# A change to a kernel

A Trainium2 kernel in raw Bass. Each change is traced through the code before it is run; then its result is given, and at the end why.

## The inputs

From the reference program:

~~~python
D_MODEL = 1024
BATCH = 1
SEQ = 512
DEPTH = 1
DEC_BATCH = 8
DEC_SEQ = 1
PAST_LEN = 4096
PAGE_SIZE = 128
MLSTM_HEADS = 4
MLSTM_WIDTH = D_MODEL
MLSTM_HEAD_DIM = MLSTM_WIDTH // MLSTM_HEADS
CHUNK = 128
S5_WIDTH = D_MODEL // 2
S5_GROUP = 16
S5_GROUPS = S5_WIDTH // S5_GROUP
S5_STATE = 64
D_FF = -(-(8 * D_MODEL) // (3 * 256)) * 256
P_TOTAL = 4 * MLSTM_WIDTH + 2 * MLSTM_HEADS + S5_WIDTH + 2 * D_MODEL
EPS = 1e-6
kernel_name = "mlstm_s5_gated_hybrid_step"
~~~

The reference program's inputs, by name, type and shape:

~~~text
x_prompt: float32 [1, 512, 1024]
x_sample: float32 [8, 1, 1024]
state_mlstm_C: float32 [1, 8, 4, 256, 256]
state_mlstm_n: float32 [1, 8, 4, 256]
state_mlstm_m: float32 [1, 8, 4]
state_s5_re: float32 [1, 8, 32, 64]
state_s5_im: float32 [1, 8, 32, 64]
norm_mix_g: float32 [1, 1024]
w_in: float32 [1, 1024, 6664]
b_in: float32 [1, 6664]
mlstm_norm_g: float32 [1, 1024]
w_a: float32 [1, 1024, 1024]
s5_A_re: float32 [1, 32, 64]
s5_A_im: float32 [1, 32, 64]
s5_log_dt: float32 [1, 32]
s5_B_re: float32 [1, 32, 64, 16]
s5_B_im: float32 [1, 32, 64, 16]
s5_C_re: float32 [1, 32, 16, 64]
s5_C_im: float32 [1, 32, 16, 64]
s5_D: float32 [1, 512]
w_glu: float32 [1, 512, 512]
b_glu: float32 [1, 512]
w_b: float32 [1, 512, 1024]
w_out: float32 [1, 1024, 1024]
norm_ffn_g: float32 [1, 1024]
w_ff1: float32 [1, 1024, 2816]
w_ff3: float32 [1, 1024, 2816]
w_ff2: float32 [1, 2816, 1024]
norm_final_g: float32 [1024]
~~~

## The kernel

This version passes the check below. Parts that the changes do not touch are left out, as marked.

~~~python
from contextlib import ExitStack
import concourse.bass as bass
from concourse import mybir
F32 = mybir.dt.float32
F32R = mybir.dt.float32r
ALU = mybir.AluOpType
ACT = mybir.ActivationFunctionType
P = 128
D = 1024
KC = D // P
SEQ, NS = 512, 8
T = SEQ + NS
HALVES = ((0, 256), (256, 264))
H, DH = 4, 256
NE = DH // P
SC = SEQ // P
# ... lines 17 to 23 left out
RING = 3
EPS = 1e-6
N_GATES = 0
N_MIX = 1
PER_HEAD = 9
# ... lines 29 to 67 left out
    def plus(self, k):
        return At(self.static + k, self.coef, self.i)
# ... lines 70 to 87 left out
        self.eng, self.sem, self.n, self.base, self.coef, self.i = eng, sem, 0, 0, 0, None
# ... lines 89 to 93 left out
    def add(self, ins):
        ins.then_inc(self.sem, 1)
        self.n += 1
    def settle(self):
        self.eng.wait_ge(self.sem, self.n if self.i is None else self.coef * self.i + self.n)
    def do(self, ins):
        self.add(ins)
        self.settle()
def build(nc, wst, xt, small, apar, vbias, c0, y_o, cp_o, mp_o, s5p_o, cs_o, ns_o, ms_o, s5s_o):
    v_scr = nc.dram_tensor("v_scratch", (NS, DH), F32, kind="Internal").ap()
    mb_scr = nc.dram_tensor("max_scratch", (H, 2, SEQ), F32, kind="Internal").ap()
    ha_scr = nc.dram_tensor("heads_scratch", (P, KC - NE, T), F32, kind="Internal").ap()
    ctx = ExitStack()
    with ctx:
        def sem(name):
            return ctx.enter_context(nc.semaphore(name))
        cursor = [-(-nc.sbuf_base // 64) * 64]
        def sb(name, shape, dt=F32, at=None, pad=0):
            n = 4
            for d in shape[1:]:
                n *= d
            if at is not None:
                assert at + n <= nc.sbuf_usable_end
                return nc.alloc_sbuf_tensor_at(name, shape, dt, offset=at)
            t = nc.alloc_sbuf_tensor_at(name, shape, dt, offset=cursor[0])
            cursor[0] += -(-(n + pad) // 64) * 64
            return t
# ... lines 121 to 143 left out
        MB = sb("max_rows", [P, 2, SEQ])
# ... lines 145 to 150 left out
        S = sb("s5_state", [P, 2, PAIRS, NCOL])
# ... lines 152 to 155 left out
        vS = sb("v_samples", [P, DH], pad=1536)
        s5p = sb("s5_prompt_out", [P, 2, 16])
        at_wt = cursor[0]
        Wt = sb("attn_weights", [P, SC, SEQ])
        KS = sb("k_scaled", [P, SC, DH])
        V = sb("V", [P, SC, DH + 1], pad=256)
        assert cursor[0] - at_wt >= 4 * KC * T
# ... lines 163 to 171 stand in the diff
        spl = sb("sample_small", [P, 5, NE * NS])
        st = sb("s5_sample_tmp", [P, 2, 2 * PAIRS * NS])
        wk4 = sb("wk_columns", [P, SC])
        m_out = sb("m_out", [H, 1 + NS])
        dn = sb("den_columns", [P, SC])
        sq4 = sb("square_sums", [P, SC])
        a_tile = sb("abar_tile", [P, 2, 3, 64 + PAIRS])
        at_cs = cursor[0]
        CS = sb("c_samples", [P, NS, NE, DH])
# ... lines 181 to 185 left out
        vB = sb("v_spread", [P, NS, DH], at=at_wt)
        def tokens_of(h):
            flat = BA[:].rearrange("p k c n -> p (k c n)") if h == H - 1 else kT[:].rearrange("p e t -> p (e t)")[:, 0:SC * DH]
            return flat.rearrange("p (i e) -> p i e", i=SC)
# ... lines 190 to 197 left out
        def hpv(name):
            return hp[:, :, HP[name][0]:HP[name][1]]
        ident = smv("ident")
# ... lines 201 to 205 left out
        gt = [sb(f"gate_tmp{k}", [H, T], at=at_wt + 4 * T * k) for k in range(5)]
# ... lines 207 to 209 left out
        par = sb("a_params", [P, 3, 272], at=at_os)
        tp = [sb(f"s5_setup{k}", [P, 272], at=at_os + 3328 + 1088 * k) for k in range(7)]
        tb = [sb(f"bbar_tmp{k}", [P, 512], at=at_ba + 2048 * k) for k in range(4)]
        tb2 = [sb(f"bbar_tmp_b{k}", [P, 512], at=at_vb + 2048 * k) for k in range(4)]
        sel = sb("sel_rows", [H, H, P], at=at_wt + 4 * T * 5 + 2048)
        r24 = sb("sample_gates", [H, 24], at=at_wt + 4 * T * 5 + 4096)
        av = gt[2][:, 0:SEQ]
# ... lines 217 to 247 left out
        G = ctx.enter_context(nc.psum_tensor("G", [P, 4, 512], F32))
        Q = ctx.enter_context(nc.psum_tensor("Q", [P, 4, 512], F32))
        A, B = 0, 2
        def gate_tile(g, m):
            return SG[:, 2 * m + g, :] if m < 2 else (t1, t2)[g][:]
        def gate_pair(g, m):
            return B if g == 0 or m >= 3 else A
        def mix_pair(g, m):
            return A if g == 1 or m >= 3 else B
# ... lines 257 to 260 left out
        unit_done = sem("unit_done")
# ... lines 262 to 264 left out
        consts, rows_in, fexp, fln, gates_ready = sem("consts"), sem("rows_in"), sem("fexp"), sem("fln"), sem("gates_ready")
        r24_raw, r24_ready, cols_done, cols_used = sem("r24_raw"), sem("r24_ready"), sem("cols_done"), sem("cols_used")
        s5_dt, s5_arg, s5_mag, s5_ang, s5_trig = sem("s5_dt"), sem("s5_arg"), sem("s5_mag"), sem("s5_ang"), sem("s5_trig")
        s5_den, s5_rden, s5_params = sem("s5_den"), sem("s5_rden"), sem("s5_params")
        pow_ready, f_ready, bbar_ready = sem("pow_ready"), sem("f_ready"), sem("bbar_ready")
        dve_own, act_own, pool_own = sem("dve_own"), sem("act_own"), sem("pool_own")
        u_ready, k0_ready, k1_ready, q0_ready, q1_ready = (sem(n) for n in ("u_ready", "k0_ready", "k1_ready", "q0_ready", "q1_ready"))
        built_ba, baq_act, uq_ready = sem("built_ba"), sem("baq_act"), sem("uq_ready")
        built, ca_built, ca_ready = sem("built"), sem("ca_built"), sem("ca_ready")
        conv_done, conv_used = sem("conv_done"), sem("conv_used")
        x_done = sem("x_done")
# ... lines 276 to 282 stand in the diff
        squared, norm_root, hn_ready, ht_done = sem("squared"), sem("norm_root"), sem("hn_ready"), sem("ht_done")
        kt_done, ks_ready, c_done, co_ready = sem("kt_done"), sem("ks_ready"), sem("c_done"), sem("co_ready")
        y_done, y_raw, ys_ready = sem("y_done"), sem("y_raw"), sem("ys_ready")
        c_in, vs_out, vb_spread, c_scaled, c_new = sem("c_in"), sem("vs_out"), sem("vb_spread"), sem("c_scaled"), sem("c_new")
# ... lines 287 to 301 left out
        def bcast(ap, axis, shape):
            return ap.unsqueeze(axis).broadcast_to(shape)
# ... lines 304 to 326 left out
        def _(act):
# ... lines 328 to 332 left out
            def after(n):
                act.wait_ge(unit_done, n.val(1, 1))
# ... lines 335 to 339 left out
            for k in range(KC):
                act.wait_ge(x_in[k // 2], 16)
                act.activation(x_sq[:, k, :], X[:, k, :], ACT.Square).then_inc(sq_ready, 1)
                if k == 1:
                    act.wait_ge(par_in, 16)
                    act.activation(par[:, 2, :], par[:, 2, :], ACT.Exp).then_inc(s5_dt, 1)
            act.wait_ge(s5_arg, 1)
            act.activation(tp[0][:], tp[0][:], ACT.Exp).then_inc(s5_mag, 1)
# ... lines 348 to 351 left out
            for half, (c0_, w) in enumerate(HALVES):
                act.wait_ge(sq_summed, half + 1)
                act.activation(rx[:, c0_:c0_ + w], Q[:, 2 + half, 0:w], ACT.Sqrt, bias=eps[:, 0:1], scale=1.0 / D).then_inc(rx_root, 1)
# ... lines 355 to 357 left out
            for half, (c0_, w) in enumerate(HALVES):
                for k in range(KC):
                    act.wait_ge(xg_ready, KC * half + k + 1)
                    copy(HH[:, k, c0_:c0_ + w], xg[k % 2][:, c0_:c0_ + w]).then_inc(hh_ready, 1)
                if half == 0:
                    act.wait_ge(s5_ang, 1)
                    act.activation(tp[4][:], tp[1][:], ACT.Sin).then_inc(s5_trig, 1)
                    act.activation(tp[5][:], tp[3][:], ACT.Sin, bias=half_pi[:, 0:1], scale=-1.0).then_inc(s5_trig, 1)
# ... lines 366 to 369 left out
            for half in range(2):
                act.activation(ub[:, 32 * half:32 * half + 32, :], G[:, B + half, 0:256].rearrange("p (b t) -> p b t", t=L),
                               ACT.Identity, bias=par_of(0, "bias")[:, 0:1])
            act.activation(YS[:, 0, SEQ:T], G[:, B + 1, 256:264], ACT.Identity, bias=par_of(0, "bias")[:, 0:1]).then_inc(u_ready, 1)
            after(At(2))
            act.wait_ge(rows_in, 1)
            act.activation(gt[2][:], gt[2][:], ACT.Exp, scale=-1.0).then_inc(fexp, 1)
            act.wait_ge(fexp, 1)
            act.activation(gt[2][:], gt[2][:], ACT.Ln, bias=1.0).then_inc(fln, 1)
            def take_q(e):
                lo, hi = (G[:, B, 0:256], G[:, B + 1, 0:264]) if e == 0 else (Q[:, 0, 0:256], Q[:, 1, 0:264])
                bias = par_of(0, "bias")[:, 3 + e:4 + e]
                act.wait_ge(unit_done, N_MIX + 4 + e)
                act.activation(qT[:, e, 0:256], lo, ACT.Identity, bias=bias)
                act.activation(qT[:, e, 256:T], hi, ACT.Identity, bias=bias).then_inc((q0_ready, q1_ready)[e], 1)
            after(At(N_MIX + 2))
            after(At(N_MIX + 3))
# ... lines 387 to 397 stand in the diff
                    act.wait_ge(mix_raw, m)
                t, pair, bias = gate_tile(g, m), gate_pair(g, m), b_merge[:, 2 * m + g:2 * m + g + 1]
                act.activation(t[:, 0:256], G[:, pair, 0:256], ACT.Sigmoid, bias=bias)
                act.activation(t[:, 256:T], G[:, pair + 1, 0:264], ACT.Sigmoid, bias=bias).then_inc(gate_ready, 1)
                high(At(gate_at(g, m) + RING))
            def glu(m):
                if m % 2 == 1:
                    after(At(AT_GLU + m // 2))
                else:
                    act.wait_ge(glu_sig, m // 2 + 1)
# ... lines 408 to 413 stand in the diff
            def body(h):
                n = At(N_MIX + PER_HEAD * h)
                def spread(q):
                    for jj in range(PAIRS):
                        for g in range(2):
                            last = copy(BAQ[32 * q:32 * q + 32, jj, :, :, 64 * g:64 * g + 64], step_rows(jj, q),
                                        scale=parity[32 * jj:32 * jj + 32, g:g + 1])
                    return last
                def pad_ca():
                    act.wait_ge(ca_built, h + 1)
                    for g in range(2):
                        r = slice(64 * g, 64 * g + 64)
# ... lines 426 to 428 left out
                def scale_cs():
                    act.wait_ge(c_in, 16 * h + 16)
                    for b in range(NS):
                        last = copy(CS[:, b, :, :], CS[:, b, :, :], scale=par_of(h, "samp")[:, b:b + 1])
                    last.then_inc(c_scaled, 1)
                if h >= 1:
                    act.wait_ge(built_ba, h + 1)
                    act.wait_ge(x_done, h)
# ... lines 437 to 442 stand in the diff
                else:
                    act.wait_ge(ha_ready, h)
                    act.wait_ge(mb_in, 16 * h)
                if h == 0:
                    act.activation(hpv("ecol"), hpv("ecol"), ACT.Exp, scale=-1.0).then_inc(ecol_ready, 1)
                for j in range(SC):
# ... lines 449 to 460 stand in the diff
                    act.wait_ge(vs_out, 16 * h + 16)
                    act.wait_ge(num_done, h + 1)
                    act.dma_start(vB[:].rearrange("p b e -> p (b e)"), v_scr.rearrange("b e -> (b e)").partition_broadcast(P)).then_inc(vb_spread, 16)
                if h == 0:
                    scale_cs()
                act.wait_ge(unit_done, n.val(1, 8))
                act.activation(oS[:, 0, 0:256], G[:, B, 0:256], ACT.Sigmoid, bias=par_of(h, "bias")[:, 5:6])
                act.activation(oS[:, 0, 256:T], G[:, B + 1, 0:264], ACT.Sigmoid, bias=par_of(h, "bias")[:, 5:6]).then_inc(o0_ready, 1)
                high(n.plus(7 + RING))
                if h == 0:
                    act.wait_ge(built_ba, 1)
                    act.wait_ge(bbar_ready, 1)
                    spread(0)
                    spread(1).then_inc(baq_act, 1)
# ... lines 475 to 482 left out
                for j in range(SC):
                    last = copy(KS[:, j, :], G[:, B + j // 2, 256 * (j % 2):256 * (j % 2) + 256], scale=wk4[:, j:j + 1])
                last.then_inc(ks_ready, 1)
                act.wait_ge(unit_done, n.val(1, 9))
                act.activation(oS[:, 1, 0:256], G[:, A, 0:256], ACT.Sigmoid, bias=par_of(h, "bias")[:, 6:7])
                act.activation(oS[:, 1, 256:T], G[:, A + 1, 0:264], ACT.Sigmoid, bias=par_of(h, "bias")[:, 6:7]).then_inc(o1_ready, 1)
# ... lines 489 to 499 left out
                for d in range(NE):
                    last = copy(CO[:, d, :], G[:, A + d, 0:DH + 1])
                last.then_inc(co_ready, 1)
                act.wait_ge(conv_done, h + 1)
                for jj in range(PAIRS):
                    for q in range(4):
                        last = copy(KZ[32 * q:32 * q + 32, jj, q:L, :],
                                    Q[32 * jj:32 * jj + 32, 3, 0:32 * (L - q)].rearrange("p (d c) -> p d c", c=32))
                last.then_inc(conv_used, 1)
                def root_of_norm():
                    act.wait_ge(squared, h + 1)
                    act.activation(sq4[:], sq4[:], ACT.Sqrt, bias=eps[:, 0:1], scale=1.0 / DH).then_inc(norm_root, 1)
                act.wait_ge(num_used, h + 1)
                for i in range(SC):
# ... lines 514 to 524 left out
                copy(emt[:], Q[:, 2, :]).then_inc(r_ready, 1)
# ... lines 526 to 541 left out
                act.activation(rs, Q[:, 2, 0:NS], ACT.Sqrt, bias=eps[:, 0:1], scale=1.0 / DH).then_inc(rms_root, 1)
                if h == H - 1:
                    root_of_norm()
                elif h >= 1:
# ... lines 546 to 551 stand in the diff
            act.wait_ge(small_out, 80)
            act.wait_ge(ha_in, 16)
            for k in range(KC - NE):
# ... lines 555 to 588 left out
            act.activation(fr[:, 0:256], Q[:, 2, 0:256], ACT.Sqrt, bias=eps[:, 0:1], scale=1.0 / D)
            act.activation(fr[:, 256:T], Q[:, 3, 0:264], ACT.Sqrt, bias=eps[:, 0:1], scale=1.0 / D).then_inc(fr_root, 1)
# ... lines 591 to 606 left out
            act.activation(fr[:, 256:T], Q[:, 3, 0:264], ACT.Sqrt, bias=eps[:, 0:1], scale=1.0 / D).then_inc(fin_root, 1)
# ... lines 608 to 612 left out
        def _(pool):
# ... lines 614 to 617 left out
            def add(o, a, b):
                own.do(tt(o, a, b, ALU.add))
# ... lines 620 to 640 left out
            def form_f():
# ... lines 642 to 651 left out
                tt(t[2], t[5], t[2], ALU.mult).then_inc(f_ready, 1)
                pool.wait_ge(f_ready, 1)
# ... lines 654 to 739 left out
            def spread_uq(h):
                pool.wait_ge(u_ready, h + 1)
                ut = YS[:, h, 0:SEQ].rearrange("p (h q b) -> p h q b", h=2, q=4)
                for jj in range(PAIRS):
                    r = slice(32 * jj, 32 * jj + 32)
# ... lines 745 to 750 left out
                pool.wait_ge(uq_ready, h + 1)
            guards = [0]
            def guard(s, value):
# ... lines 754 to 761 stand in the diff
                guard(exp_ready, h + 1)
                for j in range(SC):
# ... lines 764 to 768 left out
                if h < H - 1:
                    pool.dma_start(MB[:, 0, :], mb_scr[h + 1, 0].partition_broadcast(P)).then_inc(mb_in, 16)
            def body(h):
# ... lines 772 to 775 left out
                    pool.wait_ge(conv_done, h)
                build_bp(h)
# ... lines 778 to 785 stand in the diff
                    build_ba(h + 1)
                    pool.wait_ge(built_ba, h + 2)
                    pool.wait_ge(ca_ready, h + 1)
                    build_ca(h + 1)
                guard(co_ready, h + 1)
                pool.dma_start(cp_o[h:h + 1].rearrange("a p n -> (a p) n"), CO[:].rearrange("p a b -> p (a b)")).then_inc(co_out, 16)
                guard(c_new, h + 1)
                guard(smp_done, h + 1)
                pool.dma_start(cs_o[h:h + 1].rearrange("a p n -> (a p) n"), CS[:].rearrange("p a b c -> p (a b c)")).then_inc(cs_out, 16)
                if h < H - 1:
                    guard(cs_out, 16 * h + 16)
                    load_cs(h + 1)
                    pool.wait_ge(uq_used, h + 1)
                    spread_uq(h + 1)
# ... lines 800 to 806 stand in the diff
            mul(t[6], ai, ai)
            tt(t[2], t[2], t[6], ALU.add).then_inc(s5_den, 1)
# ... lines 809 to 819 left out
            guard(qn_ready, H)
# ... lines 821 to 823 left out
            guard(s5s_ready, H)
            pool.dma_start(s5s_o, s0).then_inc(small_out, 16)
            guard(scanned, H)
            pool.dma_start(s5p_o, s5p[:]).then_inc(small_out, 16)
            guard(ha_out, 16 * (H - 1))
            guard(cs_out, 16 * H)
            pool.dma_start(HAf[:], ha_scr).then_inc(ha_in, 16)
            guard(co_out, 16 * H).then_inc(stores_done, 1)
# ... lines 832 to 835 left out
        def _(dve):
            own = Order(dve, dve_own)
            tt, ts, stt = dve.tensor_tensor, dve.tensor_scalar, dve.scalar_tensor_tensor
            def low(n):
                dve.wait_ge(w_hi, n.val(1, 1))
                tt(WL[n.slot()][:], raw[n.slot()][:], WH[n.slot()][:].bitcast(F32), ALU.subtract).then_inc(w_lo, 1)
            def done(n):
                dve.wait_ge(unit_done, n.val(1, 1))
# ... lines 844 to 847 left out
            def take_u(h):
                n = At(N_MIX + PER_HEAD * h)
                done(n)
# ... lines 851 to 854 left out
                ts(YS[:, h, SEQ:T], G[:, B + 1, 256:264], par_of(h, "bias")[:, 0:1], None, ALU.add).then_inc(u_ready, 1)
                low(n.plus(RING))
            def k_or_q(h, j):
                n = At(N_MIX + PER_HEAD * h)
                dst, e, pair, ready = ((kT, 0, A, k0_ready), (kT, 1, B, k1_ready), (qT, 0, A, q0_ready), (qT, 1, B, q1_ready))[j]
                src = G
                if h == 0:
                    src, pair = Q, 2 * j
                done(n.plus(1 + j))
                bias = par_of(h, "bias")[:, 1 + j:2 + j]
# ... lines 865 to 901 left out
            def invert(half):
                c0_, w = HALVES[half]
                dve.wait_ge(rx_root, half + 1)
                own.do(dve.reciprocal(rx[:, c0_:c0_ + w], rx[:, c0_:c0_ + w]))
            def h_low(i):
                k, (c0_, w) = i % KC, HALVES[i // KC]
                dve.wait_ge(hh_ready, i + 1)
                tt(HL[:, k, c0_:c0_ + w], xg[k % 2][:, c0_:c0_ + w], HH[:, k, c0_:c0_ + w].bitcast(F32), ALU.subtract).then_inc(hl_ready, 1)
            invert(0)
            dve.wait_ge(gb_in, 16)
            for i in range(2 * KC):
# ... lines 913 to 921 left out
                stt(xg[k % 2][:, c0_:c0_ + w], X[:, k, c0_:c0_ + w], g_mix[:, k:k + 1], rx[:, c0_:c0_ + w], ALU.mult, ALU.mult).then_inc(xg_ready, 1)
# ... lines 923 to 943 left out
            low(At(N_MIX + RING))
# ... lines 945 to 947 left out
            done(At(0))
            bg = smv("b_gate")
            ig, fg, ab, lf, cum, mx = gt[0], gt[1], gt[2], gt[3], gt[4], gt[1]
            for c0_, w in HALVES:
                bank = A + (c0_ > 0)
                own.add(ts(ig[:, c0_:c0_ + w], G[0:4, bank, 0:w], bg[0:4, 0:1], None, ALU.add))
                own.add(ts(fg[:, c0_:c0_ + w], G[32:36, bank, 0:w], bg[32:36, 1:2], None, ALU.add))
# ... lines 955 to 959 left out
            low(At(N_MIX + 3 + RING))
            dve.wait_ge(fln, 1)
            own.do(tt(lf[:], lf[:], gt[2][:], ALU.subtract))
            own.do(dve.tensor_tensor_scan(cum[:, 0:SEQ], on4[:, 0:SEQ], lf[:, 0:SEQ], 0.0, ALU.mult, ALU.add))
            own.do(tt(av, ig[:, 0:SEQ], cum[:, 0:SEQ], ALU.subtract))
            own.do(dve.tensor_tensor_scan(mx[:, 0:SEQ], av, av, 0.0, ALU.max, ALU.max))
            own.add(dve.tensor_copy(MB[32:36, 0, :], mx[:, 0:SEQ]))
            own.do(tt(cum[:, 0:SEQ], cum[:, 0:SEQ], mx[:, 0:SEQ], ALU.add))
            own.add(dve.tensor_copy(m_out[:, 0:1], cum[:, SEQ - 1:SEQ]))
            own.do(tt(r24[:, 0:8], lf[:, SEQ:T], smv("m0")[0:4, :], ALU.add))
            own.do(tt(m_out[:, 1:1 + NS], r24[:, 0:8], ig[:, SEQ:T], ALU.max))
            own.add(tt(r24[:, 8:16], ig[:, SEQ:T], m_out[:, 1:1 + NS], ALU.subtract))
            own.add(ts(r24[:, 16:24], m_out[:, 1:1 + NS], -1.0, None, ALU.mult))
            own.do(tt(r24[:, 0:8], r24[:, 0:8], m_out[:, 1:1 + NS], ALU.subtract))
            own.do(dve.tensor_copy(sel[:], bcast(ident[0:H, 0:H], 2, [H, H, P])))
            credit(r24_raw)
            low(At(N_MIX + 4 + RING))
            dve.wait_ge(f_ready, 1)
# ... lines 978 to 980 left out
            fre, fim = (bcast(x[:, 256:272], 2, [P, 16, 32]) for x in (tp[6], tp[2]))
# ... lines 982 to 984 left out
            own.do(tt(v3(tb2[3][:]), v3(br), fim, ALU.mult))
            own.add(tt(br, tb2[0][:], tb2[1][:], ALU.subtract))
# ... lines 987 to 995 stand in the diff
                dve.wait_ge(yh_ready, m + 1)
                tt(YL[:, m, :], YS[:, m, :], YH[:, m, :].bitcast(F32), ALU.subtract).then_inc(yl_ready, 1)
            def body(h):
                n = At(N_MIX + PER_HEAD * h)
                samp = par_of(h, "samp")
                kw, t8, qn, de, rc = (spl[:, x, :].rearrange("p (d b) -> p d b", d=NE) for x in range(5))
# ... lines 1002 to 1018 stand in the diff
                dve.wait_ge(scores_done, h + 1)
                for j in range(SC):
                    w = SEQ - P * j
                    q_bank, q_off = (j, 0) if j < 2 else (2, 256 * (j - 2))
                    last = tt(Wt[:, j, P * j:SEQ], Q[:, q_bank, q_off:q_off + w], Wt[:, j, P * j:SEQ], ALU.mult)
# ... lines 1024 to 1029 stand in the diff
                own.do(tt(n_i, t8, kw, ALU.add))
                tt(qn, n_i, qT[:, :, SEQ:T], ALU.mult).then_inc(qn_ready, 1)
                if h == 0:
# ... lines 1033 to 1039 left out
                done(n.plus(7))
                low(n.plus(7 + RING))
                dve.wait_ge(num_done, h + 1)
                own.do(dve.tensor_copy(dn[:], Q[:, :, DH]))
# ... lines 1044 to 1046 left out
                own.do(tt(dn[:], dn[:], par_of(h, "ecol"), ALU.max))
# ... lines 1048 to 1050 left out
                if h == H - 1:
                    dve.wait_ge(baq_act, H)
                for i in range(SC):
                    last = ts(HT[:, i, :], Q[:, i, 0:DH], dn[:, i:i + 1], None, ALU.mult)
                    if i < SC - 1:
                        own.add(last)
                last.then_inc(num_used, 1)
                def scale_tokens():
                    dve.wait_ge(norm_root, h + 1)
                    own.do(dve.reciprocal(sq4[:], sq4[:]))
                    for i in range(SC):
                        last = ts(HT[:, i, :], HT[:, i, :], sq4[:, i:i + 1], None, ALU.mult)
                        if i < SC - 1:
                            own.add(last)
                    last.then_inc(hn_ready, 1)
                def take_tokens():
# ... lines 1067 to 1070 left out
                    for e in range(NE):
                        own.add(stt(HO[:, e, 0:SEQ], Q[:, norm_bank(h, e), :], par_of(h, "norm_g")[:, e:e + 1], oS[:, e, 0:SEQ], ALU.mult, ALU.mult))
# ... lines 1073 to 1199 left out
            for m in range(KC):
                for g in range(2):
                    t, pair = gate_tile(g, m), mix_pair(g, m)
# ... lines 1203 to 1208 left out
                    tt(t[:, 256:T], t[:, 256:T], G[:, pair + 1, 0:264], ALU.mult).then_inc(mix_used, 1)
# ... lines 1210 to 1221 left out
            for m, n in steps(dve, KC, 1, 3, N_OUT):
                done(n)
                mm = bass.ds(m.val(), 1)
                bank = 2 * ((m.static + 1) % 3)
                src = [(G if bank < 4 else Q)[:, (bank + h) % 4:(bank + h) % 4 + 1, 0:w] for h, (_, w) in enumerate(HALVES)]
                tt(X1[:, mm, 0:256], X1[:, mm, 0:256], src[0], ALU.add).then_inc(x1_half, 1)
                tt(X1[:, mm, 256:T], X1[:, mm, 256:T], src[1], ALU.add).then_inc(x1_ready, 1)
                dve.wait_ge(xfl_ready, m.val(1, 1))
                dve.tensor_copy(cur_b[:, 0:1], g_ffn[:, mm]).then_inc(curb, 1)
# ... lines 1231 to 1233 left out
                ts(xs[0][:], X1[:, mm, :].squeeze(1), cur_b[:, 0:1], None, ALU.mult).then_inc(xs_ready, 1)
# ... lines 1235 to 1239 left out
                tt(HL[:, mm, :], xs[0][:].unsqueeze(1), HH[:, mm, :].bitcast(F32), ALU.subtract).then_inc(xfl_ready, 1)
# ... lines 1241 to 1246 left out
            for f, n in steps(dve, F_TILES, 2, 3, N_FF):
# ... lines 1248 to 1250 left out
                tt(ff_a[0][:, 256:T], G[:, A + 1, 0:264], fr[:, 256:T], ALU.mult).then_inc(ffa_ready, 1)
# ... lines 1252 to 1265 left out
            for m, n in steps(dve, KC, 3, 2, N_DOWN, loops=3):
# ... lines 1267 to 1271 left out
                mm = bass.ds(m.val(), 1)
                pair = A if m.static % 2 == 0 else B
                tt(X1[:, mm, 0:256], X1[:, mm, 0:256], G[:, pair:pair + 1, 0:256], ALU.add).then_inc(x1_half, 1)
                tt(X1[:, mm, 256:T], X1[:, mm, 256:T], G[:, pair + 1:pair + 2, 0:264], ALU.add).then_inc(x2_ready, 1)
# ... lines 1276 to 1284 left out
        def _(pe):
            mm = pe.matmul
            def tiles(pair):
                t = G if pair < 4 else Q
                return [t[:, pair % 4, 0:256], t[:, pair % 4 + 1, 0:264]]
# ... lines 1290 to 1300 left out
            def unit(n, hi, lo, pair, cols=range(KC), **kw):
                pe.wait_ge(w_lo, n.val(1, 1))
                last = product(n.slot(), hi, lo, tiles(pair), cols, **kw)
                last.then_inc(unit_done, 1)
            for p in range(4):
                pe.wait_ge(sq_added, p + 1)
                for half, (c0_, w) in enumerate(HALVES):
                    last = mm(Q[:, 2 + half, 0:w], ones[:], x_sq[:, 2 * p, c0_:c0_ + w], start=p == 0, stop=p == 3)
                    if p == 3:
                        last.then_inc(sq_summed, 1)
            for half, (c0_, w) in enumerate(HALVES):
                c = slice(c0_, c0_ + w)
                for k in range(KC):
                    pe.wait_ge(hl_ready, KC * half + k + 1)
                    if half == 0 and k == 0:
                        pe.wait_ge(w_lo, 1)
                    wc = slice(P * k, P * k + 64)
                    for t, (wt, h) in enumerate(((WH, HH), (WH, HL), (WL, HH))):
                        last = mm(G[0:64, A + half, 0:w], wt[0][:, wc], h[:, k, c], start=k == 0 and t == 0, stop=k == KC - 1 and t == 2)
                    for u, out in ((1, G[:, B + half, 0:w]),) + (((2, Q[:, half, 0:w]),) if half == 0 else ()):
                        if half == 0 and k == 0:
                            pe.wait_ge(w_hi, u + 1)
                        for t, h in enumerate((HH, HL)):
                            mm(out, WH[u][:, P * k:P * k + P], h[:, k, c], start=k == 0 and t == 0, stop=False)
                if half == 1:
                    last.then_inc(unit_done, 1)
                pe.wait_ge(w_lo, 2)
                for k in range(KC):
                    last = mm(G[:, B + half, 0:w], WL[1][:, P * k:P * k + P], HH[:, k, c], start=False, stop=k == KC - 1)
                if half == 1:
                    last.then_inc(unit_done, 1)
                    for k in range(KC):
                        for t, h in enumerate((HH, HL)):
                            mm(Q[:, 1, 0:w], WH[2][:, P * k:P * k + P], h[:, k, c], start=k == 0 and t == 0, stop=False)
                pe.wait_ge(w_lo, 3)
                for k in range(KC):
                    last = mm(Q[:, half, 0:w], WL[2][:, P * k:P * k + P], HH[:, k, c], start=False, stop=k == KC - 1)
            last.then_inc(unit_done, 1)
            unit(At(N_MIX + 2), HH, HL, 6)
            pe.wait_ge(u_ready, 1)
            unit(At(N_MIX + 3), HH, HL, B)
            pe.wait_ge(k0_ready, 1)
            unit(At(N_MIX + 4), HH, HL, 4)
# ... lines 1344 to 1354 stand in the diff
                pe.wait_ge(w_lo, n.val(1, 1))
                pe.wait_ge(yl_ready, 4)
                if m < 2:
                    pe.wait_ge(gate_ready, 4 + m)
                else:
# ... lines 1360 to 1374 stand in the diff
                    for half in range(1 + t // 4):
                        for jj in range(PAIRS):
                            last = mm(Q[32 * jj:32 * jj + 32, 3, NB * t:NB * t + NB], KZ[:, jj, t - 4 * half, :],
                                      UQ[:, jj, half, 0:NB], start=t == 0, stop=False, skip_group_check=True)
                last.then_inc(uq_used, 1)
            def y_scan(h):
                pe.wait_ge(scanned, h + 1)
                for t in range(L):
                    for c in range(2):
                        for jj in range(PAIRS):
                            last = mm(Q[32 * jj:32 * jj + 32, 3, NB * t:NB * t + NB], CA[:, t + 1, c, 32 * jj:32 * jj + 32],
                                      S[:, c, jj, 0:NB], start=False, stop=t == L - 1 and c == 1, skip_group_check=True)
                last.then_inc(y_done, 1)
            def body(h):
                n = At(N_MIX + PER_HEAD * h)
                pe.wait_ge(w_lo, n.val(1, 7))
                if h == 0:
# ... lines 1392 to 1404 stand in the diff
                    pe.wait_ge(q1_ready, 1)
                else:
                    pe.wait_ge(rms_root, h)
                for j in range(SC):
                    q_bank, q_off = (j, 0) if j < 2 else (2, 256 * (j - 2))
                    for e in range(NE):
# ... lines 1411 to 1423 stand in the diff
                last.then_inc(num_done, 1)
                pe.wait_ge(o0_ready, h + 1)
                for j in range(SC):
                    for e in range(NE):
                        last = pe.transpose(G[:, B + j // 2, 256 * (j % 2) + P * e:256 * (j % 2) + P * e + P],
                                            kT[:, e, P * j:P * j + P], ident)
                last.then_inc(kt_done, 1)
                unit(n.plus(8), HH, HL, A)
                def kernels_and_steps():
# ... lines 1433 to 1435 left out
                    for jj in range(PAIRS):
                        for c in range(2):
                            last = mm(Q[32 * jj:32 * jj + 32, 3, 0:256], BPs[:, c, 32 * jj:32 * jj + 32],
# ... lines 1439 to 1442 left out
                    pe.wait_ge(baq_act, h + 1)
                    pe.wait_ge(baq_dve, 1)
                    for jj in range(PAIRS):
                        for c in range(2):
                            bank, at = B + jj // 2, 144 * (jj % 2) + 72 * c
                            for half, w in ((1, NB + NS), (0, NB)):
                                for r in range(0, P, 32):
                                    last = mm(G[r:r + 32, bank, at:at + w], BAQ[:, jj, c, 1 - half, r:r + 32], UQ[:, jj, half, 0:w],
                                              start=half == 1, stop=half == 0)
                    last.then_inc(x_done, 1)
                def c_prompt():
                    pe.wait_ge(ks_ready, h + 1)
                    pe.wait_ge(o1_ready, h + 1)
                    for d in range(NE):
                        for j in range(SC):
                            last = mm(G[:, A + d, 0:DH + 1], KS[:, j, P * d:P * d + P], V[:, j, :], start=j == 0, stop=j == SC - 1)
# ... lines 1459 to 1561 left out
            for f, n in steps(pe, F_TILES, 2, 3, N_FF, peel=1):
                if f.i is None and f.static == 0:
# ... lines 1564 to 1567 left out
                    mm(Q[:, 3, 0:264], ones[:], facc[:, 256:T], start=True, stop=True).then_inc(fsq_summed, 1)
# ... lines 1569 to 1584 left out
            mm(Q[:, 3, 0:264], ones[:], facc[:, 256:T], start=True, stop=True).then_inc(fsq_summed, 1)
def kernel(**inputs):
# ... lines 1587 to 1679 left out
    vbias = np.ascontiguousarray(b_in[2 * D:3 * D].reshape(H, DH))
# ... lines 1681 to 1700 left out
~~~

## The check

Each version is built for the chip and then run in the instruction-level simulator with its race detector on. The run must end, and the outputs must be finite and agree with the reference within bounds. A version can fail by a data race, a semaphore race, a deadlock, NaN or inf, wrong values, a read of memory that it has not written, or a refusal by the build. The simulator fills memory that was never written with NaN and refuses most reads of bytes that still belong to an earlier tile.

## Change 1, to the kernel above

~~~diff
--- before.py
+++ after.py
@@ -163,9 +163,10 @@
         at_kt = cursor[0]
         kT = sb("kT", [P, NE, T])
         qT = sb("qT", [P, NE, T])
-        vb = sb("v_bias", [P, DH])
+        vb = sb("v_bias", [P, H, NE])
         at_os = cursor[0]
         oS = sb("o_gate", [P, NE, T])
+        vT = sb("v_features", [P, NE, T], at=at_os)
         HO = sb("head_h", [P, NE, T])
         emt = sb("exp_minus_m", [P, SEQ])
         CO = sb("c_prompt_out", [P, NE, DH + 1])
@@ -276,7 +277,8 @@
         x_used = sem("x_used")
         scanned = sem("scanned")
         mb_out, mb_first, mb_in, exp_ready, w_ready = (sem(n) for n in ("mb_out", "mb_first", "mb_in", "exp_ready", "w_ready"))
-        vb_in, v_ready = sem("vb_in"), sem("v_ready")
+        vb_in, v0_done, v0_ready, v1_ready, v_turned, v_ready = (
+            sem(n) for n in ("vb_in", "v0_done", "v0_ready", "v1_ready", "v_turned", "v_ready"))
         scores_done, s_ready, ecol_ready = sem("scores_done"), sem("s_ready"), sem("ecol_ready")
         o0_ready, o1_ready = sem("o0_ready"), sem("o1_ready")
         num_done, num_used, qn_ready = sem("num_done"), sem("num_used"), sem("qn_ready")
@@ -387,11 +389,6 @@
             take_q(0)
             after(At(N_MIX + 4))
             take_q(1)
-            act.wait_ge(r24_raw, 1)
-            act.dma_start(mb_scr[:, 0, :], MB[32:32 + H, 0, :]).then_inc(mb_out, 16)
-            act.activation(r24[:], r24[:], ACT.Exp).then_inc(r24_ready, 1)
-            act.wait_ge(mb_out, 16)
-            act.dma_start(MB[:, 0, :], mb_scr[0, 0].partition_broadcast(P)).then_inc(mb_first, 16)
             def gate(g, m):
                 act.wait_ge(unit_done, gate_at(g, m) + 1)
                 if m >= 3:
@@ -408,6 +405,17 @@
                 pair = A if m % 2 == 0 else B
                 act.activation(sg[:, m, 0:256], G[:, pair, 0:256], ACT.Sigmoid, bias=b_glu[:, m:m + 1])
                 act.activation(sg[:, m, 256:T], G[:, pair + 1, 0:264], ACT.Sigmoid, bias=b_glu[:, m:m + 1]).then_inc(y2_raw, 1)
+            def take_v(h, e):
+                if e == 0:
+                    act.wait_ge(v0_done, h + 1)
+                else:
+                    act.wait_ge(unit_done, N_MIX + PER_HEAD * h + 7)
+                if h == 0 and e == 0:
+                    act.wait_ge(vb_in, 16 * H)
+                    act.wait_ge(f_ready, 1)
+                pair = A if e == 0 else B
+                act.activation(vT[:, e, 0:256], G[:, pair, 0:256], ACT.Identity, bias=vb[:, h, e:e + 1])
+                act.activation(vT[:, e, 256:T], G[:, pair + 1, 0:264], ACT.Identity, bias=vb[:, h, e:e + 1]).then_inc((v0_ready, v1_ready)[e], 1)
             def gelu(h):
                 act.wait_ge(y_raw, h + 1)
                 act.activation(YS[:, h, :], YS[:, h, :], ACT.Gelu_apprx_tanh).then_inc(ys_ready, 1)
@@ -437,6 +445,7 @@
                     spread(0)
                     spread(1)
                 if h == 0:
+                    take_v(0, 1)
                     act.wait_ge(gates_ready, 1)
                     act.wait_ge(packed, 1)
                     act.wait_ge(mb_first, 16)
@@ -449,12 +458,13 @@
                     last = act.activation(Wt[:, j, P * j:SEQ], MB[:, 0, P * j:SEQ], ACT.Exp,
                                           bias=par_of(h, "acol")[:, j:j + 1], scale=-1.0)
                 last.then_inc(exp_ready, 1)
+                if h >= 1:
+                    take_v(h, 0)
+                    spread(2)
+                    spread(3).then_inc(baq_act, 1)
+                    take_v(h, 1)
                 after(n.plus(5))
-                if h >= 1:
-                    spread(2)
                 after(n.plus(6))
-                if h >= 1:
-                    spread(3).then_inc(baq_act, 1)
                 act.wait_ge(v_ready, h + 1)
                 act.dma_start(v_scr, vS[P - NS:P, :]).then_inc(vs_out, 16)
                 def spread_samples():
@@ -546,6 +556,12 @@
                     gelu(h - 1)
                 if h < H - 1:
                     after(n.plus(13))
+            take_v(0, 0)
+            act.wait_ge(r24_raw, 1)
+            act.dma_start(mb_scr[:, 0, :], MB[32:32 + H, 0, :]).then_inc(mb_out, 16)
+            act.activation(r24[:], r24[:], ACT.Exp).then_inc(r24_ready, 1)
+            act.wait_ge(mb_out, 16)
+            act.dma_start(MB[:, 0, :], mb_scr[0, 0].partition_broadcast(P)).then_inc(mb_first, 16)
             for h in range(H):
                 body(h)
             gate(1, 1)
@@ -754,8 +770,6 @@
                 g = guards[0] = guards[0] + 1
                 pool.wait_ge(s, value)
                 return tt(junk_p[:, g:g + 1], junk_p[:, 0:1], junk_p[:, 0:1], ALU.mult)
-            def load_vb(h):
-                pool.dma_start(vb[:], vbias[h:h + 1].rearrange("a n -> (a n)").partition_broadcast(P)).then_inc(vb_in, 16)
             def load_cs(h):
                 pool.dma_start(CS[:].rearrange("p a b c -> p (a b c)"), c0[h:h + 1].rearrange("a p n -> (a p) n")).then_inc(c_in, 16)
             def mask(h):
@@ -778,8 +792,6 @@
                 if h == 0:
                     scan_powers()
                 if h < H - 1:
-                    guard(v_ready, h + 1)
-                    load_vb(h + 1)
                     pool.wait_ge(baq_act, h + 1)
                     pool.wait_ge(baq_dve, 1)
                     take_powers(h + 1)
@@ -800,7 +812,9 @@
                     guard(ha_ready, h + 1)
                     pool.dma_start(ha_scr[:, 2 * h:2 * h + 2, :], HO[:]).then_inc(ha_out, 16)
             p0, p1 = pt[0][:], pt[1][:]
-            load_vb(0)
+            with nc.allow_non_contiguous_dma(reason="value bias per feature"):
+                for h in range(H):
+                    pool.dma_start(vb[:, h, :], vbias[h].rearrange("(e p) -> p e", p=P)).then_inc(vb_in, 16)
             guard(xg_ready, 2 * KC)
             load_cs(0)
             mul(t[2], ar, ar)
@@ -987,9 +1001,9 @@
             tt(bi, tb2[2][:], tb2[3][:], ALU.add).then_inc(bbar_ready, 1)
             own.settle()
             dve.wait_ge(cols_done, 1)
-            own.add(dve.tensor_copy(hpv("ecol").rearrange("p h j -> p j h"), G[:, B + 1, 32:32 + SC * H].rearrange("p (j h) -> p j h", h=H)))
-            own.add(dve.tensor_copy(hpv("acol").rearrange("p h j -> p j h"), G[:, B + 1, 0:SC * H].rearrange("p (j h) -> p j h", h=H)))
-            own.do(dve.tensor_copy(hpv("samp"), G[:, B + 1, 64:64 + 24 * H].rearrange("p (h n) -> p h n", n=24)))
+            own.add(dve.tensor_copy(hpv("ecol").rearrange("p h j -> p j h"), Q[:, 3, 32:32 + SC * H].rearrange("p (j h) -> p j h", h=H)))
+            own.add(dve.tensor_copy(hpv("acol").rearrange("p h j -> p j h"), Q[:, 3, 0:SC * H].rearrange("p (j h) -> p j h", h=H)))
+            own.do(dve.tensor_copy(hpv("samp"), Q[:, 3, 64:64 + 24 * H].rearrange("p (h n) -> p h n", n=24)))
             dve.memset(V[:, :, DH:DH + 1], 1.0).then_inc(gates_ready, 1)
             dve.wait_ge(gates_ready, 1)
             def y_low(m):
@@ -1002,17 +1016,9 @@
                 def take_y(g):
                     dve.wait_ge(y_done, g + 1)
                     stt(YS[:, g, 0:SEQ], YS[:, g, 0:SEQ], par_of(g, "skip"), Q[:, 3, :], ALU.mult, ALU.add).then_inc(y_raw, 1)
+                low(n.plus(5 + RING))
                 if h >= 1:
                     take_y(h - 1)
-                dve.wait_ge(vb_in, 16 * h + 16)
-                if h >= 1:
-                    dve.wait_ge(vs_out, 16 * h)
-                done(n.plus(6))
-                for half in range(2):
-                    own.add(tt(V[:, 2 * half:2 * half + 2, 0:DH], G[:, A + half, :].rearrange("p (j e) -> p j e", j=2),
-                               bcast(vb[:], 1, [P, 2, DH]), ALU.add))
-                tt(vS[:], G[:, B, 0:DH], vb[:], ALU.add).then_inc(v_ready, 1)
-                low(n.plus(5 + RING))
                 low(n.plus(6 + RING))
                 dve.wait_ge(w_ready, h + 1)
                 own.do(dve.tensor_copy(wk4[:], Wt[:, :, SEQ - 1]))
@@ -1024,6 +1030,12 @@
                     if j < SC - 1:
                         own.add(last)
                 last.then_inc(s_ready, 1)
+                dve.wait_ge(v_turned, h + 1)
+                if h >= 1:
+                    dve.wait_ge(vs_out, 16 * h)
+                for half in range(2):
+                    own.add(dve.tensor_copy(V[:, 2 * half:2 * half + 2, 0:DH], G[:, A + half, :].rearrange("p (j e) -> p j e", j=2)))
+                dve.tensor_copy(vS[96:P, :], Q[96:P, 3, 0:DH]).then_inc(v_ready, 1)
                 own.add(tt(kw, kT[:, :, SEQ:T], bcast(samp[:, 8:16], 1, [P, NE, NS]), ALU.mult))
                 n_i = n0[:, h, :, :]
                 own.do(tt(t8, n_i, bcast(samp[:, 0:8], 1, [P, NE, NS]), ALU.mult))
@@ -1344,11 +1356,11 @@
             def gate_columns():
                 pe.wait_ge(r24_raw, 1)
                 for j in range(SC):
-                    pe.transpose(G[:, B + 1, H * j:H * j + H], av[:, P * j:P * j + P], ident[0:H, 0:H])
-                    pe.transpose(G[:, B + 1, 32 + H * j:32 + H * j + H], gt[4][:, P * j:P * j + P], ident[0:H, 0:H])
+                    pe.transpose(Q[:, 3, H * j:H * j + H], av[:, P * j:P * j + P], ident[0:H, 0:H])
+                    pe.transpose(Q[:, 3, 32 + H * j:32 + H * j + H], gt[4][:, P * j:P * j + P], ident[0:H, 0:H])
                 pe.wait_ge(r24_ready, 1)
                 for h in range(H):
-                    last = mm(G[:, B + 1, 64 + 24 * h:64 + 24 * h + 24], sel[:, h, :], r24[:], start=True, stop=True)
+                    last = mm(Q[:, 3, 64 + 24 * h:64 + 24 * h + 24], sel[:, h, :], r24[:], start=True, stop=True)
                 last.then_inc(cols_done, 1)
             def glu(m):
                 n = At(AT_GLU + m // 2)
@@ -1360,15 +1372,28 @@
                     pe.wait_ge(y2_raw, m - 1)
                 product(n.slot(), YH, YL, tiles(A if m % 2 == 0 else B), range(4), w0=4 * (m % 2)).then_inc(
                     glu_sig if m % 2 == 0 else unit_done, 1)
-            def v_tile(n, tile):
-                cols = slice(P * tile, P * tile + P) if tile < 4 else slice(T - P, T)
-                out = G[:, A + tile // 2, 256 * (tile % 2):256 * (tile % 2) + 256] if tile < 4 else G[:, B, 0:256]
+            def v_unit(n, e):
                 for k in range(KC):
                     sl = n.plus(5 + k // 4).slot()
-                    wc = slice(256 * (k % 4), 256 * (k % 4) + 256)
+                    wc = slice(256 * (k % 4) + P * e, 256 * (k % 4) + P * e + P)
                     for t, (w, h) in enumerate(((WH, HH), (WH, HL), (WL, HH))):
-                        last = mm(out, h[:, k, cols], w[sl][:, wc], start=k == 0 and t == 0, stop=k == KC - 1 and t == 2)
+                        for o, (c0_, width) in zip(tiles(A if e == 0 else B), HALVES):
+                            last = mm(o, w[sl][:, wc], h[:, k, c0_:c0_ + width], start=k == 0 and t == 0, stop=k == KC - 1 and t == 2)
                 return last
+            def turn_v(h):
+                pe.wait_ge(v0_ready, h + 1)
+                pe.wait_ge(v1_ready, h + 1)
+                for i in range(SC):
+                    for e in range(NE):
+                        at = 256 * (i % 2) + P * e
+                        pe.transpose(G[:, A + i // 2, at:at + P], vT[:, e, P * i:P * i + P], ident)
+                if h >= 1:
+                    pe.wait_ge(y_raw, h)
+                else:
+                    pe.wait_ge(gates_ready, 1)
+                for e in range(NE):
+                    last = pe.transpose(Q[:, 3, P * e:P * e + P], vT[:, e, T - P:T], ident)
+                last.then_inc(v_turned, 1)
             def conv(h):
                 pe.wait_ge(conv_used, h + 1)
                 for t in range(L):
@@ -1392,13 +1417,11 @@
                     pe.wait_ge(rows_in, 1)
                 else:
                     pe.wait_ge(q0_ready, h + 1)
-                for tile in range(5):
-                    if tile == 3 and h >= 1:
-                        y_scan(h - 1)
-                    if tile == 4:
-                        pe.wait_ge(q0_ready if h == 0 else q1_ready, h + 1)
-                    last = v_tile(n, tile)
-                last.then_inc(unit_done, 2)
+                v_unit(n, 0).then_inc(v0_done, 1)
+                pe.wait_ge(q0_ready if h == 0 else q1_ready, h + 1)
+                v_unit(n, 1).then_inc(unit_done, 2)
+                if h >= 1:
+                    y_scan(h - 1)
                 pe.wait_ge(k1_ready, h + 1)
                 if h == 0:
                     gate_columns()
@@ -1411,13 +1434,10 @@
                         last = mm(Q[:, q_bank, q_off:q_off + SEQ - P * j], kT[:, e, P * j:P * j + P], qT[:, e, P * j:SEQ],
                                   start=e == 0, stop=e == NE - 1)
                 last.then_inc(scores_done, 1)
-                pe.wait_ge(v_ready, h + 1)
-                if h == 0:
-                    pe.wait_ge(gates_ready, 1)
+                turn_v(h)
                 unit(n.plus(7), HH, HL, B)
                 pe.wait_ge(s_ready, h + 1)
-                if h >= 1:
-                    pe.wait_ge(y_raw, h)
+                pe.wait_ge(v_ready, h + 1)
                 for i in range(SC):
                     for j in range(i + 1):
                         last = mm(Q[:, i, 0:DH + 1], Wt[:, j, P * i:P * i + P], V[:, j, :], start=j == 0, stop=j == i)
~~~

### Trace

1. Hunks, in order.
 - `vb` becomes `[P, H, NE]`; new `vT` `[P, NE, T]` sits at `at_os`, over `oS`.
 - Semaphores `v0_done`, `v0_ready`, `v1_ready`, `v_turned` are added.
 - ACT: the r24/MB block moves behind a new `take_v(0, 0)`; `take_v` reads G pair A or B. In the body, `take_v(0,1)` comes first for h=0; for h>=1 `take_v(h,0)`, spread(2), spread(3), `take_v(h,1)` come before `after(n+5)`.
 - Pool: `load_vb` and the `v_ready` guard go; four small DMAs fill `vb`.
 - DVE: gate columns are read from Q bank 3; `low(n+8)` moves ahead of `take_y`; V and vS are copied after `v_turned`.
 - PE: gate columns go to Q bank 3; `v_unit` and `turn_v` replace `v_tile`; `y_scan` and the waits move.

2. Space and overlay. `vb` shrinks from 1024 bytes to 32, padded to 64, so the total falls. `vT` is 2*520*4 = 4160 bytes. From `at_os`, `par` takes 0..3264 and `tp[0]` 3328..4416, so `vT` covers `par` and most of `tp[0]`. Can setup still need them? `take_v(0,0)` waits `f_ready` 1. After that DVE reads `tp[6]` and `tp[2]`; `tp[2]` starts at 3328+2176 = 5504, outside `vT`. Pool's later power code is left out, so a read of `par` or `tp[0]` there cannot be tested. Any overlay hung on `at_kt` is also left out.

3. Bias. `vb[:, h, :]` is [128, 2] and the source `(e p) -> p e` is [128, 2] with step 128, inside `allow_non_contiguous_dma`. Four DMAs add 16 each, and the only wait is `16 * H` = 64, the full total, so no partial count can satisfy it. Bias column e belongs to features 128e..128e+127, matching `wc = 256*(k%4)+P*e`.

4. `v_unit`. The stationary operand is 128 weight columns, the moving operand is 256 or 264 tokens, and each half has its own bank. start is set at k=0,t=0 for each bank, so neither group clears the other. For h=0 pair A held the gate rows; PE waits `rows_in`. Pair B held q0; PE waits `q0_ready` before e=1. For h>=1, q0 in A and q1 in B are covered by `q0_ready` and `q1_ready` at h+1.

5. unit_done. Before the body for h=0 it is 6. `v_unit(n,1)` adds 2, giving 8, and `take_v(0,1)` waits N_MIX+7 = 8. For h=2 the wait is 1+18+7 = 26, the count after units 24 and 25. `v0_done` reaches h+1 once per head. For h=3 the wait is 35, by the same count.

6. Startup deadlock? PE needs w_lo 8, which is `low(At(N_MIX+3+RING))`, index 7, placed before DVE's `fln` wait. ACT has issued fln and both `take_q` before `take_v(0,0)`. `f_ready` comes from Pool after ACT's earlier exp and sin work; DVE has passed its own setup. r24_ready comes next on ACT, while PE waits for it only in `gate_columns`, after both v units. `take_v(0,1)` needs only unit_done 8, already issued ahead. DVE's cols_done wait comes after its own r24_raw. No cycle in the printed lines.

7. Moved `low(n+8)`. It overwrites WL of the slot that held n+5, and no `done(n.plus(6))` precedes it now. `low` waits w_hi of that index, and ACT reaches `after(n.plus(5))` only after `take_v(h,1)`, which waited for the end of both v units. The inner part of `after` is left out, but ACT's other `high(n.plus(7 + RING))` shows the same pairing of a finished unit and its slot. The slot is therefore free.

8. Steady deadlock, h=1? DVE stands at w_hi for n+8. ACT needs built_ba 2, x_done 1, ha_ready 1, mb_in 16, then v0_done 2 and unit_done 17. PE needs q0_ready 2 and q1_ready 2 before these, and w_lo for n+6. The handoffs for q and those lows belong to the end of DVE's previous body as far as the printed order shows; `after(n.plus(13))` on ACT covers next n+4. `y_scan(0)` comes after the v increment on PE, so ACT does not need it. DVE then reaches `take_y(0)`, whose y_done needs `scanned`. The scan code is left out, but its wait existed before the last v tile previously, when DVE's `done(n+6)` also depended on it.

9. Q bank 3. For h=0, k1 was in Q 2 and 3; `k1_ready` precedes `gate_columns`. DVE reads the columns before `gates_ready`, and `turn_v` waits `gates_ready` before its Q3 transposes. Scores use Q 0..2, so the concurrent DVE read of bank 3 is not a collision; the Trainium skill's PSUM page makes collisions a matter of bank and quadrant. For h>=1 the order is conv(h-1), `y_scan(h-1)`, y_done, `take_y`, y_raw h, then transposes. The accumulation ends before they overwrite the bank. num with i=3 overwrites Q3 only after `v_ready`, incremented by the vS copy.

10. G banks in `turn_v`. Transposes into A follow v0_ready, and unit n+7 into B follows v1_ready, after ACT's read of B. Tile i goes to bank A+i//2 at 256*(i%2)+128e; the copy `(j e)` with j=2 reads 256-column tiles in that order. i=0 gives bank 0 columns 0..255, i=3 gives bank 1 columns 256..511. Unit n+8 rewrites A after PE's `v_ready` wait.

11. vS. Tokens T-P..T-1 = 392..519 give samples in partitions 120..127. `vS[96:P]` starts on a quadrant and covers them; the DMA reads `vS[P-NS:P]`. Partitions 0..95 stay unwritten, with no printed reader. Rewrites wait `vs_out` 16h. The V copies precede the vS copy on DVE, whose queue is strict FIFO by the TensorE page's account of VectorE, and the next op touching these is on PE after v_ready.

12. `vT` against `oS`. ACT's oS write waits unit_done of n+7, which PE issues after the transposes; matmuls complete in program order. The next `take_v(h+1,0)` comes after `ha_ready` h+1, whose HO data consumed oS. Both hold.

13. BAQ: spreads still follow x_done h; the earlier `baq_act` lets Pool rebuild BA only after all four spreads of h>=1. Pool loses the `v_ready` guard, which protected only the single `vb` buffer; `vb` is now never reloaded.

14. Weighing. Bank handoffs, counts and token order close. The riskiest access is `vT` over `par`/`tp[0]`, closed as far as printed by `act.wait_ge(f_ready, 1)`; left-out overlays are the residue, which would be a race. The forecast is a pass.

Verdict before the run: it passes the check (chance of passing: 77 in 100).

### Result

The version passed the check.

## Why change 1 passed

A near version failed with a data race:

~~~text
PsumBankConflict: PSUM bank conflict (core 0): Activation READ(G) and the earlier PE WRITE(G) both use PSUM bank 3, partitions 0-31, and nothing orders them: the earlier instruction is PE instruction #404 and engine Activation is only synchronized with PE instructions through #392.
Prior Instruction I-4123 :  PE Matmult out=[dt.float32@G_set+1672:[[2048, 128], [1, 24]]] in=[dt.float32@sample_gates_137_set:[[24, 4], [1, 24]], dt.float32@sel_rows_136_set+384:[[512, 4], [1, 128]]] start_tensor_calc=True stop_tensor_calc=True tile_size=(32, 128) tile_position=(0, 0)  update:S[cols_done]++1
[cut]
~~~

From that version to this one:

~~~diff
--- before.py
+++ after.py
@@ -1002,7 +1002,7 @@
             own.settle()
             dve.wait_ge(cols_done, 1)
-            own.add(dve.tensor_copy(hpv("ecol").rearrange("p h j -> p j h"), G[:, B + 1, 32:32 + SC * H].rearrange("p (j h) -> p j h", h=H)))
-            own.add(dve.tensor_copy(hpv("acol").rearrange("p h j -> p j h"), G[:, B + 1, 0:SC * H].rearrange("p (j h) -> p j h", h=H)))
-            own.do(dve.tensor_copy(hpv("samp"), G[:, B + 1, 64:64 + 24 * H].rearrange("p (h n) -> p h n", n=24)))
+            own.add(dve.tensor_copy(hpv("ecol").rearrange("p h j -> p j h"), Q[:, 3, 32:32 + SC * H].rearrange("p (j h) -> p j h", h=H)))
+            own.add(dve.tensor_copy(hpv("acol").rearrange("p h j -> p j h"), Q[:, 3, 0:SC * H].rearrange("p (j h) -> p j h", h=H)))
+            own.do(dve.tensor_copy(hpv("samp"), Q[:, 3, 64:64 + 24 * H].rearrange("p (h n) -> p h n", n=24)))
             dve.memset(V[:, :, DH:DH + 1], 1.0).then_inc(gates_ready, 1)
             dve.wait_ge(gates_ready, 1)
@@ -1357,9 +1357,9 @@
                 pe.wait_ge(r24_raw, 1)
                 for j in range(SC):
-                    pe.transpose(G[:, B + 1, H * j:H * j + H], av[:, P * j:P * j + P], ident[0:H, 0:H])
-                    pe.transpose(G[:, B + 1, 32 + H * j:32 + H * j + H], gt[4][:, P * j:P * j + P], ident[0:H, 0:H])
+                    pe.transpose(Q[:, 3, H * j:H * j + H], av[:, P * j:P * j + P], ident[0:H, 0:H])
+                    pe.transpose(Q[:, 3, 32 + H * j:32 + H * j + H], gt[4][:, P * j:P * j + P], ident[0:H, 0:H])
                 pe.wait_ge(r24_ready, 1)
                 for h in range(H):
-                    last = mm(G[:, B + 1, 64 + 24 * h:64 + 24 * h + 24], sel[:, h, :], r24[:], start=True, stop=True)
+                    last = mm(Q[:, 3, 64 + 24 * h:64 + 24 * h + 24], sel[:, h, :], r24[:], start=True, stop=True)
                 last.then_inc(cols_done, 1)
             def glu(m):
@@ -1390,4 +1390,6 @@
                 if h >= 1:
                     pe.wait_ge(y_raw, h)
+                else:
+                    pe.wait_ge(gates_ready, 1)
                 for e in range(NE):
                     last = pe.transpose(Q[:, 3, P * e:P * e + P], vT[:, e, T - P:T], ident)
@@ -1434,6 +1436,4 @@
                 last.then_inc(scores_done, 1)
                 turn_v(h)
-                if h == 0:
-                    pe.wait_ge(gates_ready, 1)
                 unit(n.plus(7), HH, HL, B)
                 pe.wait_ge(s_ready, h + 1)
~~~

The easiest place to break is `gate_columns()`, issued on PE right after `v_unit(n, 1)` with only k1_ready and r24_raw waited before its transposes. `take_v(0, 1)` on ACT still reads the second half of that unit from `G[:, pair + 1, 0:264]`, pair B, which is bank 3 of G. Neither wait says that ACT has finished; `r24_ready` comes before `take_v(0, 1)` in ACT's order.

The near version wrote the columns to `G[:, B + 1, ...]`. The message names that pair: the ACT read of G against the PE matmul that increments cols_done, with ACT synchronized only through #392 and the write at #404. By the printed code the write could also replace value features before ACT takes them.

Here the columns go to `Q[:, 3, ...]`. Its last user was k1, read by DVE (`src, pair = Q, 2 * j`), and `pe.wait_ge(k1_ready, h + 1)` frees it. The new `pe.wait_ge(gates_ready, 1)` inside `turn_v` holds the sample transposes into bank 3 of Q until DVE has copied the columns. The old copy of that wait, after `turn_v(h)`, would be too late. Scores use banks 0 to 2 of Q.

The deciding rule, from the message and the PSUM page, is that two engines on one bank and quadrant must be ordered.

The trace in hindsight. The forecast was right. Step 9 decided it: k1_ready before the columns, gates_ready before the Q3 transposes. The trace never set ACT's bank 3 read in `take_v(0, 1)` against `gate_columns()`, the hazard for which the columns left G, and named the `vT` overlay as riskiest instead. Steps 2, 8 and 12 leaned on left-out lines: Pool's later use of `par`, the scan, and the increment of ha_ready. The pass settles those doubts for the simulator only; the chip was not run.

To carry over. When a PSUM evacuation moves to another engine or later in its order, check every following PE write to that bank for a wait on the new reader. If scratch results move to another bank, check both that bank's previous reader and its next writer.
